# Conditioned network of recurrent, windowed-attention, global-attention and gated feed-forward blocks

A Trainium2 kernel in Tile, and a series of changes to it. Each change is traced through the code, then its result is given.

The network alternates three kinds of block: `even` (convolution, gated linear recurrence and windowed attention), `odd` (global attention) and `ffn`. Most large products run on TensorE in the form of `mm3`, three float32r products of hi and lo halves that `halves` makes with a ScalarE Copy and a subtraction. Weights are loaded by DMA into three `raw` slots, split into eight `whi` and eight `wlo` slots, and multiplied into PSUM tiles of tag `acc`; longer-lived activations share the 23 slots of `c3`. `ada_steps` is a generator whose steps `tick` mixes into other work, and `attention` runs scores ahead of transposes and value products. Tile orders the engines by tracked reads and writes, gives each tile its slot at its first write, and keeps instructions passed to `late` in program order.

## The inputs

The reference program's inputs, by name, type and shape:

~~~text
x: float32 [1, 512, 1024]
c: float32 [1, 1024]
ctx: float32 [1, 256, 1024]
c_ctx: float32 [1024]
w_ada: float32 [2, 1024, 9216]
b_ada: float32 [2, 9216]
norm_pre: float32 [2, 3, 1024]
norm_post: float32 [2, 3, 1024]
ffn_w_gate: float32 [2, 2, 1024, 2816]
ffn_w_up: float32 [2, 2, 1024, 2816]
ffn_w_down: float32 [2, 2, 2816, 1024]
even_w_in: float32 [1, 1024, 1792]
even_conv_w: float32 [1, 4, 512]
even_conv_b: float32 [1, 512]
lru_w_a: float32 [1, 2, 8, 64, 64]
lru_b_a: float32 [1, 2, 512]
lru_w_x: float32 [1, 2, 8, 64, 64]
lru_b_x: float32 [1, 2, 512]
lru_lambda: float32 [1, 2, 512]
attn_sink: float32 [1, 8]
even_w_out: float32 [1, 1024, 1024]
odd_w_in: float32 [1, 1024, 1536]
odd_q_norm: float32 [1, 128]
odd_k_norm: float32 [1, 128]
odd_w_out: float32 [1, 1024, 1024]
~~~

## The kernel

This version passes the check below. Parts that the changes do not touch are left out, as marked.

~~~python
import numpy as np
import concourse.bass as bass
import concourse.tile as tile
from concourse import mybir
F32 = mybir.dt.float32
F32R = mybir.dt.float32r
AF = mybir.ActivationFunctionType
ALU = mybir.AluOpType
AX = mybir.AxisListType
P = 128
D = 1024
KD = D // P
T = 512
CTX = 256
DFF = 2816
NF = DFF // P
EPS = 1e-6
CH = 384
class Net:
    STAG = 4
    def __init__(self, tc, a, out, stop=99):
        self.tc, self.nc, self.a, self.out, self.stop = tc, tc.nc, a, out, stop
    def run(self):
        tc = self.tc
        with tc.tile_pool(name="sb", bufs=1) as sb, \
             tc.tile_pool(name="dr", bufs=1, space=bass.MemoryType.DRAM) as self.dp:
# ... lines 27 to 34 left out
    def psum_pool(self, name):
        self.pools.append(self.tc.tile_pool(name=name, bufs=1, space=bass.MemoryType.PSUM, reuse_waits="tile"))
        return self.pools[-1].__enter__()
    def psum_phase(self, all=False):
        while len(self.pools) > (0 if all else 1):
            self.pools.pop().__exit__(None, None, None)
        self.nph = getattr(self, "nph", 0) + 1
        self.accs = 4 if all else 3
        self.pp = self.psum_pool(f"psum{self.nph}")
    def consts(self):
        nc, cp, a = self.nc, self.cp, self.a
        self.ident = cp.tile([P, P], F32, name="ident")
        nc.gpsimd.dma_start(self.ident, a["ident"])
        self.sc = cp.tile([P, KD, 32], F32, name="sc")
        nc.sync.dma_start(self.sc, a["cvec"])
        nc.scalar.activation(self.sc, self.sc, AF.Silu)
        self.mhalf = cp.tile([P, 8], F32, name="mhalf")
        nc.vector.memset(self.mhalf, -0.5)
        self.gpre = cp.tile([P, 6, KD], F32, name="gpre")
        nc.gpsimd.dma_start(self.gpre, a["gpre"])
        self.identr = cp.tile([P, P], F32R, name="identr")
# ... lines 56 to 58 left out
    def c3(self, shape, dt, name):
        return self.sb.tile(shape, dt, tag="c3", bufs=23, name=name)
    def late(self, ins):
        return self.tc.keep_in_program_order(ins)
    def ps(self, name):
        return self.pps.tile([P, 512], F32, tag="ps", bufs=2, name=name)
    def acc(self, name):
        return self.pp.tile([P, 1024], F32, tag="acc", bufs=self.accs, name=name)
    def ada(self, p):
        for _ in self.ada_steps(p):
            pass
    def tick(self, n=1):
        while n and self.bg:
            try:
                next(self.bg[0])
                n -= 1
            except StopIteration:
                self.bg.pop(0)
    def flush(self):
        self.tick(1 << 30)
    def ada_steps(self, p):
        nc, cp = self.nc, self.cp
        acc = self.adatile(f"ada{p}")
        for k in range(KD):
            raws = []
            for b in range(2):
                l, j = divmod(2 * p + b, 9)
                src, name = self.a["w_ada"][l, k * P:(k + 1) * P, j * D:(j + 1) * D], f"wa{p}_{k}{b}"
                if p > 2 or (p == 0 and k > 5):
                    for h in range(2):
                        if p == 0:
                            raws.append(self.c3([P, 512], F32, f"{name}{h}"))
                        else:
                            raws.append(self.ws.tile([P, 512], F32, tag=("whi", "wlo")[h], bufs=8, name=f"{name}{h}"))
                        ins = nc.sync.dma_start(raws[-1], src[:, h * 512:(h + 1) * 512])
                        if p == 0:
                            self.late(ins)
                    continue
                t = self.spare.pop(0) if self.spare else self.ws.tile([P, D], F32, tag="raw", bufs=3, name=name)
                ins = nc.sync.dma_start(t, src)
                if p == 0:
                    self.late(ins)
                raws += [t[:, 0:512], t[:, 512:]]
            for g in range(4):
                nc.tensor.matmul(acc[32 * g:32 * g + 32, :], lhsT=self.sc[:, k, :],
                                 rhs=raws[g], start=(k == 0), stop=(k == KD - 1), skip_group_check=True)
            yield
        adt = self.bp.tile([P, 2, 512], F32, tag="bu", bufs=2, name=f"adt{p}")
        rows, post = adt[:, 0], adt[:, 1]
        nc.sync.dma_start(rows, self.a["b_ada"][p])
        nc.vector.tensor_add(rows, acc, rows)
        kinds = [(2 * p + b) % 9 % 3 for b in range(2)]
        if any(k != 2 for k in kinds):
            tp = self.adatile(f"adt{p}")
            for q in range(4):
                nc.tensor.transpose(tp[:, q * P:(q + 1) * P], rows[:, q * P:(q + 1) * P], self.ident)
            cols = cp.tile([P, 4, 2, 4], F32, name=f"cols{p}")
            nc.vector.tensor_copy(cols, tp.rearrange("p (q g w) -> p g w q", q=4, g=4)[:, :, 0:2, :])
            for b in range(2):
# ... lines 118 to 121 left out
                elif kinds[b] == 1:
                    gs = cp.tile([P, 2, 2, 4], F32, name=f"gs{i}")
# ... lines 124 to 128 left out
        for b in range(2):
# ... lines 130 to 135 left out
            gd = self.dp.tile([2, D], F32, name=f"gd{i}")
# ... lines 137 to 140 left out
    def load_gate(self, i, ctx=True):
        g = []
        for v in range(2 if ctx else 1):
            t = self.bp.tile([P, D], F32, tag=f"G{v}", name=f"G{i}_{v}")
            self.nc.gpsimd.dma_start(t, self.growd[i][v:v + 1, :].to_broadcast([P, D]))
            g.append(t)
        return g
    def raw(self, src, name):
        t = self.ws.tile([P, src.shape[-1]], F32, tag="raw", bufs=3, name=name)
        self.nc.sync.dma_start(t, src)
        return t
    def weights(self, src, name):
        raw = self.raw(src, name)
        n = src.shape[-1]
        return [self.split(raw[:, i:min(i + 512, n)], f"{name}_{i}") for i in range(0, n, 512)]
    def wtile(self, s, n, name):
        return self.ws.tile([P, n], F32R, tag="w" + s, bufs=8, name=name + s)
    def split(self, src, name):
        hi, lo = (self.wtile(s, src.shape[-1], name) for s in ("hi", "lo"))
        self.halves(hi, lo, src)
        return hi, lo
    def halves(self, hi, lo, src, eng=None):
        self.nc.scalar.activation(hi, src, AF.Copy)
        (eng or self.nc.vector).tensor_sub(lo, src, hi.bitcast(F32))
    def mm3(self, out, ah, al, bh, bl, first, last):
        mm = self.nc.tensor.matmul
        mm(out, lhsT=ah, rhs=bh, start=first, stop=False)
        mm(out, lhsT=ah, rhs=bl, start=False, stop=False)
        mm(out, lhsT=al, rhs=bh, start=False, stop=last)
    def rms_r(self, ss, n, name):
        nc = self.nc
        v = self.bp.tile([P, 1], F32, tag="tiny", bufs=12, name=name + "v")
        nc.vector.tensor_scalar(v, ss, 1.0 / n, EPS, op0=ALU.mult, op1=ALU.add)
        r = self.bp.tile([P, 1], F32, tag="tiny", bufs=12, name=name + "r")
        nc.gpsimd.tensor_tensor(r, v, self.mhalf[:, 0:1], op=ALU.pow)
        return r
    def new_u(self, nm, sizes=(CH, CH)):
        return [[self.up.tile([P, KD, n], F32R, tag=f"u{c}{s}", name=f"u{nm}_{c}{s}") for s in "hl"]
                for c, n in enumerate(sizes)]
    def make_u(self, x, z, t, i_shift, u, c, j, sums, name, early=None):
# ... lines 181 to 190 left out
        else:
            ut = bp.tile([P, KD, P], F32, tag="bu", bufs=2, name=name + "ut")
# ... lines 193 to 206 left out
    def junk(self, name):
        return self.bp.tile([P, D], F32, tag="junk", bufs=1, name=name + "q")
    def normed(self, x, z, name):
        nc = self.nc
        ss = self.bp.tile([P, 1], F32, tag="tiny", bufs=12, name=name + "ss")
        nc.scalar.activation(self.junk(name) if x is z else z, x, AF.Square, accum_out=ss)
        r = self.rms_r(ss, D, name)
        nc.gpsimd.tensor_scalar(z, x, r[:, 0:1], 1.0, op0=ALU.mult, op1=ALU.mult)
    def turned(self, tp, z, h):
        for q in range(4):
            k = 4 * h + q
            self.nc.tensor.transpose(tp[:, q * P:(q + 1) * P], z[:, k * P:(k + 1) * P], self.ident)
        return tp
    class Sums:
        def __init__(self, net, u, n, nm):
            self.net, self.u, self.n, self.nm = net, u, n, nm
            self.first, self.parts = {}, []
        def prepare(self):
            nc = self.net.nc
            for j in range(self.n // P):
                self.first[j] = [self.net.c3([P, 4, P], F32, f"b{h}{j}_{self.nm}") for h in range(2)]
                for h in range(2):
                    hi, lo = (x[:, 4 * h:4 * h + 4, j * P:(j + 1) * P].bitcast(F32) for x in self.u[0])
                    nc.gpsimd.tensor_add(self.first[j][h], hi, lo)
# ... lines 231 to 240 left out
        def most(self):
            self.tt = [[[self.net.c3([P, 2, self.n], F32R, f"t{i}{e}{q}_{self.nm}") for q in range(2)] for e in "hl"] for i in range(3)]
            for j, xs in self.parts:
                js = slice(j * P, (j + 1) * P)
                for (hi, lo), x in zip(self.tt, xs):
                    for q in range(2):
                        self.net.halves(hi[q][:, :, js], lo[q][:, :, js], x[:, 2 * q:2 * q + 2])
        def last(self):
            for j, (_, x) in self.first.items():
                self.net.halves(*(self.u[1][e][:, 0:4, j * P:(j + 1) * P] for e in range(2)), x)
    def boundary(self, t, y, g, xsrc, xdst, nxt, name):
        nc, bp = self.nc, self.bp
        g = g[1 if t < 2 else 0]
        y1 = bp.tile([P, D], F32, tag="by", bufs=3, name=name + "y")
        junk = self.junk(name)
        cut = [slice(0, 512), slice(512, D)]
        ss = bp.tile([P, 2], F32, tag="ss", bufs=6, name=name + "s")
# ... lines 258 to 263 left out
        def rest():
            x = bp.tile([P, D], F32, tag="bx", bufs=2, name=name + "x")
# ... lines 266 to 274 left out
    def ffn(self, l, s, u, sums, tiles, gate, finish, hook=None, joint=False):
        nc = self.nc
        n = len(tiles[0]) * P
        hd = self.dp.tile([NF, P, 2 * n], F32, name=f"hd{l}{s}")
        h, w = {}, {}
        def weights(f):
            return [self.weights(self.a["wgu"][l, s, f, b], f"w{l}{s}{f}{b}") for b in range(2)]
        def products(f, c):
# ... lines 283 to 309 left out
        for c in range(1 if joint else 2):
            def lhs(k, c=c):
                t = self.c3([P, 2 * n if joint else n], F32, f"hr{l}{s}{c}_{k}")
                nc.sync.dma_start(t, hd[k] if joint else hd[k][:, c * n:(c + 1) * n])
                if not joint:
                    return self.hilo(t, f"hh{l}{s}{c}_{k}")
                hl = [self.c3([P, 2 * n], F32R, f"hh{l}{s}{e}_{k}") for e in "hl"]
                self.halves(*hl, t)
                return hl
            self.type2(f"d{l}{s}{c}", NF, lhs, 2 * m if joint else m,
                       lambda k: self.a["w_down"][l, s, k * P:(k + 1) * P, :],
                       lambda j, acc, c=c: finish(c + j // m, j % m, acc, g), hook=hook if c == 1 else None)
    def strassen(self, l, s, u, sums, n, hd, joint):
        nc = self.nc
# ... lines 324 to 327 left out
        def product(out, a, b, first):
            for k in range(4):
                ks = slice(k * P, (k + 1) * P)
                ah, al, bh, bl = a[0][:, ks], a[1][:, ks], b[0][k], b[1][k]
                mm = lambda x, y, **kw: nc.tensor.matmul(out, lhsT=x, rhs=y, skip_group_check=True, **kw)
                mm(ah, bh, start=first and k == 0, stop=False)
                mm(ah, bl, start=False, stop=False)
                mm(al, bh, start=False, stop=k == 3)
        def job(p, b, h):
            nm = f"{l}{s}{p}{b}"
            r1, r2 = (self.raw(self.a["wgu"][l, s, 2 * p + e, b], f"w{nm}{e}") for e in range(2))
            a11 = self.split(r1[:, 0:512], nm + "a11")
            a12 = self.split(r1[:, 512:], nm + "a12")
            a22 = self.split(r2[:, 512:], nm + "a22")
            x3, x4, x1, x2 = r1[:, 0:512], r1[:, 512:], r2[:, 0:512], r2[:, 512:]
            nc.vector.tensor_sub(x3, x1, x3)
            nc.vector.tensor_add(x1, x1, x2)
            nc.vector.tensor_add(x2, x3, x2)
            nc.vector.tensor_sub(x4, x4, x2)
            s1, s2, s4, s3 = (self.split(x, f"{nm}s{i}") for i, x in ((1, x1), (2, x2), (4, x4), (3, x3)))
            y, z, x, y2 = (self.pp.tile([P, 512], F32, tag=t, bufs=2, name=f"{t}{i}{nm}")[:, 0:n]
                           for i, t in enumerate(("py", "pz", "px", "py")))
            self.tick()
            cp = [self.c3([P, 2, n], F32, f"cp{nm}{i}") for i in range(2)]
            def copy(i, src):
                t = cp[i // 2][:, i % 2]
                nc.scalar.activation(t, src, AF.Copy)
                return t
            def out(f, c, acc, t):
                hc = h[f][:, c * n:(c + 1) * n]
                nc.vector.tensor_add(t, acc, t)
                if b == 0:
                    nc.scalar.activation(hc, t, AF.Silu)
                else:
                    nc.vector.tensor_mul(hc, t, hc)
            product(x, a11, b11, True)
            u1 = copy(0, x)
            product(y, a12, b21, True)
            out(0, 0, y, u1)
            product(z, s1, t1, True)
            u5 = copy(1, z)
            product(x, s2, t2, False)
# ... lines 370 to 385 left out
    def type2(self, nm, nk, lhs, nt, wsrc, finish, n=D, hook=None):
        nc = self.nc
        accs = [self.acc(f"{nm}a{j}") for j in range(nt)]
        last = []
        for k in range(nk):
            if k % 2 and self.later:
                self.later.pop(0)()
            if hook and k == nk // 2:
                hook()
            e = (k, self.weights(wsrc(k), f"{nm}w{k}"), lhs(k))
            self.rest()
            if k < nk - self.STAG:
                for j in range(nt):
                    self.t2mm(accs[j], e, j, nk, n)
            else:
                last.append(e)
        for j in range(nt):
            for half in [0, 512] if nt == 4 and j == 3 else [None]:
                for e in last:
                    self.t2mm(accs[j], e, j, nk, n, half)
            finish(j, accs[j])
    def rest(self):
        while self.rests:
            self.rests.pop(0)()
    def t2mm(self, acc, e, j, nk, n, half=None):
        mm = self.nc.tensor.matmul
        k, w, x = e
        js = slice(j * P, (j + 1) * P)
        for xi, ws in ((0, (0, 1)), (1, (0,))):
            for wi in ws:
                for h in range(0, n, 512) if half is None else [half]:
                    mm(acc[:, h:min(h + 512, n)], lhsT=x[xi][:, js], rhs=w[h // 512][wi], start=(k == 0 and xi == 0 and wi == 0),
                       stop=(k == nk - 1 and xi == 1))
    def type1(self, nm, src, nf, u, finish):
        for f0 in range(0, nf, 3):
            fs = range(f0, min(f0 + 3, nf))
            w = [self.weights(src(f), f"{nm}w{f}") for f in fs]
            self.rest()
            acc = [self.acc(f"{nm}a{f}") for f in fs]
            for c in range(2):
                for f in fs:
                    for k in range(KD):
                        ks = slice(k % 4 * P, (k % 4 + 1) * P)
                        wh, wl = w[f - f0][k // 4]
                        self.mm3(acc[f - f0][:, c * 512:c * 512 + CH], wh[:, ks], wl[:, ks],
                                 u[c][0][:, k, :], u[c][1][:, k, :], k == 0, k == KD - 1)
            for f in fs:
                finish(f, acc[f - f0])
    def hilo(self, src, name):
        n = src.shape[-1]
        t = self.c3([P, 2, n], F32R, name)
        self.nc.scalar.activation(t[:, 0], src, AF.Copy)
        self.nc.vector.tensor_sub(t[:, 1], src, t[:, 0].bitcast(F32))
        return t[:, 0], t[:, 1]
    def even_consts(self):
        nc, sb, a = self.nc, self.sb, self.a
        cw = sb.tile([P, 4, 5], F32, name="cw")
        self.late(nc.gpsimd.dma_start(cw, a["conv"]))
        gb = sb.tile([P, 16], F32, name="gb")
        self.late(nc.gpsimd.dma_start(gb, a["lrub"]))
        rope = self.c3([P, 2, 4, 64], F32, "rope")
        self.late(nc.gpsimd.dma_start(rope, a["rope_win"]))
        mask = self.c3([P, 2, P], F32, "mask")
        self.late(nc.gpsimd.dma_start(mask, a["mask"]))
        maskr = sb.tile([P, 2, P], F32R, name="maskr")
        nc.vector.tensor_copy(maskr, mask)
        sink = sb.tile([P, 8], F32, name="sink")
        self.late(nc.gpsimd.dma_start(sink, a["sink"].to_broadcast([P, 8])))
        nsink = sb.tile([P, 8], F32, name="nsink")
        nc.vector.tensor_scalar(nsink, sink, -1.0, None, op0=ALU.mult)
        self.ec = (cw, gb, rope, maskr, sink, nsink) + self.softplus8(a["lam"])
    def even(self, u, gate_i, finish):
        nc, sb, a = self.nc, self.sb, self.a
        cw, gb, rope, maskr, sink, nsink, nsp, psp = self.ec
        xc = []
        def conv(f, acc):
            xa = sb.tile([P, 774], F32, tag="by", bufs=3, name=f"xa{f}")
            for lo, hi in ((0, 2), (258, 261), (773, 774)):
                self.late(nc.gpsimd.memset(xa[:, lo:hi], 0.0))
            nc.scalar.activation(xa[:, 2:258], acc[:, 0:256], AF.Copy)
            nc.scalar.activation(xa[:, 261:389], acc[:, 256:384], AF.Copy)
            nc.scalar.activation(xa[:, 389:773], acc[:, 512:896], AF.Copy)
            x = self.c3([P, 768], F32, f"xc{f}")
            for t in range(4):
                for o, i, n in ((0, 0, 256), (256, 259, 512)):
                    if t == 0:
                        nc.vector.tensor_scalar(x[:, o:o + n], xa[:, i:i + n], cw[:, f, 0:1], cw[:, f, 4:5], op0=ALU.mult, op1=ALU.add)
                    else:
                        nc.vector.scalar_tensor_tensor(x[:, o:o + n], xa[:, i + t:i + t + n], cw[:, f, t:t + 1], x[:, o:o + n],
                                                       op0=ALU.mult, op1=ALU.add)
            xc.append(x)
        self.type1("xa", lambda f: a["wi1"][f], 4, u, conv)
        hs = [self.c3([P, 768], F32, f"hs{f}") for f in range(4)]
        def lru(f):
            gw = self.c3([P, 4, P], F32, f"gw{f}")
            self.late(nc.gpsimd.dma_start(gw, a["lruw"][f]))
            g = {}
            for d in range(2):
                for w in range(2):
                    acc = self.acc(f"lg{f}{d}{w}")
                    for c in range(2):
                        nc.tensor.matmul(acc[:, c * 512:c * 512 + CH], lhsT=gw[:, 2 * d + w, :],
                                         rhs=xc[f][:, c * CH:(c + 1) * CH], start=True, stop=True)
                    s = self.c3([P, 768], F32, f"lr{f}{d}{w}")
                    e = (d * 2 + w) * 4 + f
                    ins = nc.scalar.activation(s.rearrange("p (c n) -> p c n", c=2),
                                               acc.rearrange("p (c n) -> p c n", c=2)[:, :, 0:CH], AF.Sigmoid, bias=gb[:, e:e + 1])
                    if not g:
                        self.late(ins)
                    g[d, w] = s
            av, q = {}, {}
            for d in range(2):
                df = d * 4 + f
                av[d] = sb.tile([P, 768], F32, tag="bx", bufs=2, name=f"la{f}{d}")
                ins = nc.scalar.activation(av[d], g[d, 0], AF.Exp, scale=nsp[:, df:df + 1])
                if d == 0:
                    self.late(ins)
                nc.scalar.activation(g[d, 0], g[d, 0], AF.Tanh, scale=psp[:, df:df + 1])
                nc.gpsimd.tensor_mul(g[d, 1], g[d, 1], xc[f])
                q[d] = sb.tile([P, 768], F32, tag="by", bufs=3, name=f"lq{f}{d}")
                nc.vector.tensor_mul(q[d], av[d], av[d])
                nc.vector.scalar_tensor_tensor(g[d, 0], q[d], 1.0, g[d, 0], op0=ALU.add, op1=ALU.mult)
            for d in range(2):
                ins = nc.scalar.activation(g[d, 0], g[d, 0], AF.Sqrt)
                if d == 0:
                    self.late(ins)
                nc.vector.tensor_mul(g[d, 1], g[d, 1], g[d, 0])
            op = dict(op0=ALU.mult, op1=ALU.add)
            nc.vector.tensor_tensor_scan(hs[f], av[0], g[0, 1], 0.0, **op)
            rv = lambda x, lo, hi: x[:, lo:hi][:, ::-1]
            b, o = g[1, 1], q[1]
            nc.vector.tensor_tensor_scan(rv(o, 0, 256), rv(av[1], 0, 256), rv(b, 0, 256), 0.0, **op)
            nc.vector.tensor_tensor_scan(rv(o, 256, 768), rv(av[1], 256, 768), rv(b, 256, 768), o[:, 0:1], **op)
            nc.vector.tensor_add(hs[f], hs[f], o)
        ya = []
        def gate(f, acc):
            g = self.c3([P, 768], F32, f"ya{f}")
            nc.scalar.activation(g.rearrange("p (c n) -> p c n", c=2), acc.rearrange("p (c n) -> p c n", c=2)[:, :, 0:CH], AF.Copy)
            ya.append(g)
        for f in range(4):
            lru(f)
            self.type1(f"ga{f}", lambda _: a["wi1"][4 + f], 1, u, gate)
        kt = [[self.c3([P, 768], F32R, f"kt{s}{v}") for v in range(2)] for s in "hl"]
        qs, vs = {}, {}
        qst = {}
        def roped(src, t, name):
            nh = 10
            o = self.c3([P, nh * 64], F32, name)
            if t < 2:
                nc.scalar.activation(o, src, AF.Copy)
                return o
            t2 = self.c3([P, nh * 64], F32, name + "s")
            bc = lambda x: x.unsqueeze(1).to_broadcast([P, nh, x.shape[-1]])
            s3, o3 = src.rearrange("p (h d) -> p h d", h=nh), o.rearrange("p (h d) -> p h d", h=nh)
            t3 = t2.rearrange("p (h d) -> p h d", h=nh)
            nc.vector.tensor_mul(o3, s3, bc(rope[:, 0, t - 2, :]))
            nc.vector.tensor_mul(t3[:, :, 0::2], s3[:, :, 1::2], bc(rope[:, 1, t - 2, 0::2]))
            nc.vector.tensor_mul(t3[:, :, 1::2], s3[:, :, 0::2], bc(rope[:, 1, t - 2, 1::2]))
            nc.gpsimd.tensor_add(o, o, t2)
            return o
        def qkv(t, acc):
            qk = roped(acc[:, 0:640], t, f"qk{t}")
            q, k = qk[:, 0:512], qk[:, 512:640]
            qp = sb.tile([P, 8, 2, 64], F32R, tag="bu", bufs=2, name=f"qp{t}")
            q3 = q.rearrange("p (h d) -> p h d", h=8)
            nc.scalar.activation(qp[:, :, 0, :], q3, AF.Copy)
            nc.vector.tensor_sub(qp[:, :, 1, :], q3, qp[:, :, 0, :].bitcast(F32))
            kp = sb.tile([P, 2, 2, 2, 64], F32R, tag="bu", bufs=2, name=f"kp{t}")
            k3 = k.rearrange("p (h d) -> p h d", h=2)
            for e in range(2):
                nc.scalar.activation(kp[:, 0, :, e, :], k3, AF.Copy)
            for e in range(2):
                nc.vector.tensor_sub(kp[:, 1, :, e, :], k3, kp[:, 0, :, e, :].bitcast(F32))
            if t % 3 == 0:
                qst["v"] = self.c3([P, 3, 2, 2, 64], F32R, f"vt{t}")
                qst["q"] = sb.tile([P, 3, 8, P], F32R, tag=("u0h", "u0l")[t // 3], name=f"qt{t}")
            vt = qst["v"][:, t % 3]
            v3 = acc[:, 640:768].rearrange("p (h d) -> p h d", h=2)
            nc.scalar.activation(vt[:, :, 0, :], v3, AF.Copy)
            nc.vector.tensor_sub(vt[:, :, 1, :], v3, vt[:, :, 0, :].bitcast(F32))
            vs[t] = vt
            qt = qst["q"][:, t % 3]
            for h in range(2):
                tp = self.ps(f"qT{t}{h}").bitcast(F32R)
                for e in range(4):
                    nc.tensor.transpose(tp[:, e * P:(e + 1) * P], qp[:, 4 * h + e], self.identr)
                nc.scalar.activation(qt[:, 4 * h:4 * h + 4, :], tp.bitcast(F32), AF.Copy)
            qs[t] = qt
            tp = self.ps(f"kT{t}").bitcast(F32R)
            for e in range(4):
                nc.tensor.transpose(tp[:, e * P:(e + 1) * P], kp[:, e // 2, e % 2], self.identr)
            for s in range(2):
                for h in range(2):
                    o = (2 * s + h) * P
                    nc.scalar.activation(kt[s][h][:, t * P:(t + 1) * P], tp[:, o:o + P].bitcast(F32), AF.Copy)
        def gelu():
            for f in range(4):
                self.late(nc.scalar.activation(ya[f], ya[f], AF.Gelu_apprx_tanh))
                nc.vector.tensor_mul(ya[f], ya[f], hs[f])
        for c in range(2):
            if c == 1:
                gelu()
            self.type2(f"qkv{c}", KD, lambda k: (u[c][0][:, k, :], u[c][1][:, k, :]), 3,
                       lambda k: a["even_w_in"][k * P:(k + 1) * P, D:], lambda j, acc: qkv(3 * c + j, acc), n=768)
        ott = sb.tile([P, 2, 4, CH], F32, tag="u1l", name="ott")
        self.ptb = [sb.tile([P, 3, 2, 512], F32R, tag="u1h", name="ptb"), 0]
        self.attention([self.win_group(t, kv, qs[t], kt, vs, sink, nsink, maskr,
                                       ott[:, t // 3, :, (t % 3) * P:(t % 3 + 1) * P]) for t in (0, 2, 3, 4, 1, 5) for kv in range(2)], 1)
        g = self.load_gate(*gate_i)
        for c in range(2):
            def lhs(k, c=c):
                src = ya[k][:, c * CH:(c + 1) * CH] if k < 4 else ott[:, c, k - 4, :]
                return self.hilo(src, f"oh{c}{k}")
            self.type2(f"eo{c}", KD, lhs, 3, lambda k: a["even_w_out"][k * P:(k + 1) * P, :],
                       lambda j, acc, c=c: finish(c, j, acc, g))
    def softplus8(self, src):
        nc, sb = self.nc, self.sb
        new = lambda n: sb.tile([P, 8], F32, name="sp" + n)
        lam, ab, e, pl, mx, nsp, psp = (new(n) for n in ("l", "a", "e", "p", "m", "n", "o"))
        self.late(nc.gpsimd.dma_start(lam, src))
        nc.vector.tensor_scalar(mx, lam, -1.0, 0.0, op0=ALU.mult, op1=ALU.max)
        nc.vector.scalar_tensor_tensor(ab, mx, 2.0, lam, op0=ALU.mult, op1=ALU.add)
# ... lines 608 to 612 left out
        nc.vector.tensor_mul(s2, s, s)
        self.late(nc.vector.memset(pl, 1.0 / 17))
        for n in (15, 13, 11, 9, 7, 5, 3, 1):
            nc.vector.tensor_mul(pl, pl, s2)
# ... lines 617 to 622 left out
    def pt(self, tp):
        b, n = self.ptb
        self.ptb[1] = (n + 1) % 3
        self.nc.scalar.activation(b[:, n, 0], tp, AF.Copy)
        self.nc.vector.tensor_sub(b[:, n, 1], tp, b[:, n, 0].bitcast(F32))
        return b[:, n, 0], b[:, n, 1]
    def attention(self, groups, lag):
        self.psum_phase()
        self.adatile = lambda name: self.pp.tile([P, 512], F32, tag="b", bufs=1, name=name)
        ahead = [lambda G=G, g=g: G.scores(g) for G in groups for g in range(4)]
        for _ in range(6):
            ahead.pop(0)()
        due = []
        def values():
            G, i, p = due.pop(0)
            if i == 0:
                G.begin()
            G.pv(i, p)
            if i == len(G.keys) - 1:
                G.end()
        for cur in groups:
            for e in range(max(4, len(cur.keys))):
                if ahead and e < 4:
                    ahead.pop(0)()
                if e < len(cur.keys):
                    due.append((cur, e, cur.turn(e)))
                if len(due) > lag:
                    values()
                if e in (0,2,3):
                    self.tick()
        while due:
            values()
        self.flush()
        self.psum_phase()
        self.adatile = self.ps
    def win_group(self, t, kv, q, kt, vs, sink, nsink, maskr, ot):
# ... lines 659 to 672 left out
        sm = sb.tile([P, 3, 4], F32, tag="sm", bufs=3, name=f"sm{t}{kv}")
# ... lines 674 to 677 left out
        G = Group()
        G.keys = keys
        def scores(g):
            h = kv * 4 + g
            s = net.pp.tile([P, 1024], F32, tag="s", bufs=2, name=f"s{t}{h}")
# ... lines 683 to 689 left out
            mx = sb.tile([P, 1], F32, tag="mx", bufs=4, name=f"mx{t}{h}")
# ... lines 691 to 699 left out
        def begin():
            G.av = net.pp.tile([P, 512], F32, tag="av", bufs=1, name=f"av{t}{kv}")
        def turn(i):
            tp = net.ps(f"pT{t}{kv}{i}")
            for g in range(4):
                nc.tensor.transpose(tp[:, g * P:(g + 1) * P], pt[g][:, i * P:(i + 1) * P], net.ident)
            return net.pt(tp)
        def pv(i, p):
            ph, pl = p
            w = vs[keys[i]][:, kv].rearrange("p e d -> p (e d)")
            mm(G.av, lhsT=w, rhs=ph, start=(i == 0), stop=False)
            mm(G.av, lhsT=w, rhs=pl, start=False, stop=(i == nk - 1))
        def end():
            a4 = G.av.rearrange("p (g q) -> p g q", g=4)
            sh = sb.tile([P, 2, P], F32, tag="junk", bufs=1, name=f"sh{t}{kv}")
            for e in range(2):
                me, other = slice(64 * e, 64 * e + 64), slice(64 - 64 * e, 128 - 64 * e)
                nc.scalar.activation(sh[me], a4[other, e::2, :], AF.Copy)
                nc.vector.tensor_add(ot[me, 2 * kv:2 * kv + 2, :], a4[me, e::2, :], sh[me])
        G.scores, G.begin, G.turn, G.pv, G.end = scores, begin, turn, pv, end
        return G
    def odd_consts(self):
        nc, a = self.nc, self.a
        gains = self.c3([P, 4, P], F32, "gains")
        for i in range(4):
            self.late(nc.gpsimd.dma_start(gains[:, i, :], a["qkgain"][i:i + 1, :].to_broadcast([P, P])))
        tab = []
        for t in range(4):
            rope = self.c3([P, 2, P], F32, f"rope2{t}")
            self.late(nc.gpsimd.dma_start(rope, a["rope_glb"][t]))
            tb = self.c3([P, 2, 2, P], F32, f"tab{t}")
            for w in range(2):
                nc.gpsimd.tensor_mul(tb[:, w], rope, gains[:, 2 * w:2 * w + 2, :])
            tab.append(tb)
        self.oc = (gains, tab)
    def odd(self, u, gate_i, finish):
        nc, sb, a = self.nc, self.sb, self.a
        gains, tab = self.oc
        kt = [[self.c3([P, 768], F32R, f"okt{s}{v}") for v in range(2)] for s in "hl"]
        qs, vs, rq = {}, {}, {}
        qtt = []
        sc = 128 ** -0.5
        def rms(src, nh, name):
            sq = sb.tile([P, nh, P], F32, tag="bu", bufs=2, name=name + "q")
            nc.scalar.activation(sq, src, AF.Square)
            ss = sb.tile([P, nh], F32, tag=f"oss{nh}", bufs=2, name=name + "s")
            nc.vector.reduce_sum(ss, sq, axis=AX.X)
            nc.vector.tensor_scalar(ss, ss, 1.0 / P, EPS, op0=ALU.mult, op1=ALU.add)
            r = sb.tile([P, nh], F32, name=name + "r")
            nc.gpsimd.tensor_tensor(r, ss, self.mhalf[:, 0:nh], op=ALU.pow)
            return r
        def roped(s3, t, nh, w, name):
            o = sb.tile([P, nh, P], F32, tag="bx", bufs=2, name=name + "o")
            t2 = sb.tile([P, nh, P], F32, tag="by", bufs=3, name=name + "t")
            bc = lambda x: x.unsqueeze(1).to_broadcast([P, nh, x.shape[-1]])
            tb = tab[t - 2][:, w]
            nc.vector.tensor_mul(o, s3, bc(tb[:, 0, :]))
            nc.vector.tensor_mul(t2[:, :, 0::2], s3[:, :, 1::2], bc(tb[:, 1, 0::2]))
            nc.vector.tensor_mul(t2[:, :, 1::2], s3[:, :, 0::2], bc(tb[:, 1, 1::2]))
            nc.vector.tensor_add(o, o, t2)
            return o
        def kvf(t, acc):
            s3 = acc[:, 0:256].rearrange("p (h d) -> p h d", h=2)
            vs[t] = self.hilo(acc[:, 256:512], f"ov{t}")
            r = rms(s3, 2, f"ok{t}")
            if t < 2:
                o = sb.tile([P, 2, P], F32, tag="bx", bufs=2, name=f"ok{t}o")
                for h in range(2):
                    nc.vector.scalar_tensor_tensor(o[:, h, :], s3[:, h, :], r[:, h:h + 1], gains[:, 2, :], op0=ALU.mult, op1=ALU.mult)
            else:
                o = roped(s3, t, 2, 1, f"ok{t}")
                for h in range(2):
                    nc.vector.tensor_scalar(o[:, h, :], o[:, h, :], r[:, h:h + 1], None, op0=ALU.mult)
            tp = self.ps(f"okT{t}")
            for h in range(2):
                nc.tensor.transpose(tp[:, h * P:(h + 1) * P], o[:, h, :], self.ident)
            ks = slice(t * P, (t + 1) * P)
            for h in range(2):
                t3 = tp[:, h * P:(h + 1) * P]
                nc.scalar.activation(kt[0][h][:, ks], t3, AF.Copy)
                nc.vector.tensor_sub(kt[1][h][:, ks], t3, kt[0][h][:, ks].bitcast(F32))
        def qf(t, acc):
            s3 = acc.rearrange("p (h d) -> p h d", h=8)
            o = roped(s3, t, 8, 0, f"oq{t}")
            r = rms(s3, 8, f"oq{t}")
            rn = sb.tile([P, 2, 8], F32, name=f"orq{t}")
            for e in range(2):
                nc.vector.tensor_scalar(rn[:, e, :], r, (sc, -sc)[e], None, op0=ALU.mult)
            rq[t] = rn
            qt = []
            for s in range(2):
                i = 2 * (t - 2) + s
                if i % 3 == 0:
                    qtt.append(sb.tile([P, 3, 8, P], F32R, tag=("u0h", "u0l", "u1h")[i // 3], name=f"oqt{i}"))
                qt.append(qtt[i // 3][:, i % 3])
            for h in range(2):
                tp = self.ps(f"oqT{t}{h}")
                for e in range(4):
                    nc.tensor.transpose(tp[:, e * P:(e + 1) * P], o[:, 4 * h + e, :], self.ident)
                hs = slice(4 * h, 4 * h + 4)
                t3 = tp.rearrange("p (h n) -> p h n", h=4)
                nc.scalar.activation(qt[0][:, hs, :], t3, AF.Copy)
                nc.vector.tensor_sub(qt[1][:, hs, :], t3, qt[0][:, hs, :].bitcast(F32))
            qs[t] = qt
        for kind, c in ("kv", 0), ("kv", 1), ("q", 0), ("q", 1):
            x0 = 2 if kind == "q" and c == 0 else 0
            lhs = lambda k: (u[c][0][:, k, x0 * P:], u[c][1][:, k, x0 * P:])
            cols = slice(0, D) if kind == "q" else slice(D, D + 512)
            fin = qf if kind == "q" else kvf
            self.type2(f"o{kind}{c}", KD, lhs, 3 - x0, lambda k: a["odd_w_in"][k * P:(k + 1) * P, cols],
                       lambda j, acc: fin(3 * c + x0 + j, acc), n=cols.stop - cols.start)
        self.ptb = [sb.tile([P, 3, 2, 512], F32R, tag="u1l", name="optb"), 0]
        ots = [[self.c3([P, 2, 2 * P], F32, f"oot{c}{i}") for i in range(4)] for c in range(2)]
        self.attention([self.glb_group(t, kv, qs[t], rq[t], kt, vs, ots[(t - 2) // 2], t % 2) for t in range(2, 6) for kv in range(2)], 2)
        g = self.load_gate(*gate_i)
        for c in range(2):
            self.type2(f"oo{c}", KD, lambda k: self.hilo(ots[c][k // 2][:, k % 2, :], f"ooh{c}{k}"), 2,
                       lambda k: a["odd_w_out"][k * P:(k + 1) * P, :], lambda j, acc: finish(c, j, acc, g))
    def glb_group(self, t, kv, q, rn, kt, vs, ot, j):
        nc, sb = self.nc, self.sb
        den = sb.tile([P, 3, 4], F32, tag="sm", bufs=3, name=f"osm{t}{kv}")[:, 0]
        net, pt = self, []
        class Group:
            keys = list(range(6))
        G = Group()
        def scores(g):
            h = kv * 4 + g
            s = net.pp.tile([P, 1024], F32, tag="s", bufs=2, name=f"os{t}{h}")
            for c in range(2):
                ks = slice(c * CH, (c + 1) * CH)
                net.mm3(s[:, c * 512:c * 512 + CH], q[0][:, h, :], q[1][:, h, :], kt[0][kv][:, ks], kt[1][kv][:, ks], True, True)
            s3 = s.rearrange("p (c n) -> p c n", c=2)[:, :, 0:CH]
            mx = sb.tile([P, 1], F32, tag="mx", bufs=4, name=f"omx{t}{h}")
            nc.vector.reduce_max(mx, s3, axis=AX.XY)
            nm = sb.tile([P, 1], F32, tag="onm", bufs=4, name=f"onm{t}{h}")
            nc.vector.tensor_mul(nm, mx, rn[:, 1, h:h + 1])
            pr = net.c3([P, 768], F32, f"op{t}{h}")
            nc.scalar.activation(pr.rearrange("p (c n) -> p c n", c=2), s3, AF.Exp, scale=rn[:, 0, h:h + 1], bias=nm,
                                 accum_out=den[:, g:g + 1])
            nc.vector.reciprocal(den[:, g:g + 1], den[:, g:g + 1])
            nc.gpsimd.tensor_scalar(pr, pr, den[:, g:g + 1], 1.0, op0=ALU.mult, op1=ALU.mult)
            pt.append(pr)
        def begin():
            G.av = net.pp.tile([P, 512], F32, tag="av", bufs=1, name=f"oav{t}{kv}")
        def turn(i):
            tp = net.ps(f"opT{t}{kv}{i}")
            for g in range(4):
                nc.tensor.transpose(tp[:, g * P:(g + 1) * P], pt[g][:, i * P:(i + 1) * P], net.ident)
            return net.pt(tp)
        def pv(i, p):
            ph, pl = p
            vh, vl = (v[:, kv * P:(kv + 1) * P] for v in vs[i])
            net.mm3(G.av, vh, vl, ph, pl, i == 0, i == 5)
        def end():
            a3 = G.av.rearrange("p (g q) -> p g q", g=4)
            for i in range(2):
                nc.scalar.activation(ot[2 * kv + i][:, :, j * P:(j + 1) * P], a3[:, 2 * i:2 * i + 2, :], AF.Copy)
        G.scores, G.begin, G.turn, G.pv, G.end = scores, begin, turn, pv, end
        return G
    def body(self):
# ... lines 860 to 863 left out
        self.spare = [self.sb.tile([P, D], F32, tag=t, bufs=b, name=f"spare{t}{i}") for t, b in (("bx", 2), ("bu", 2), ("G0", 1), ("G1", 1))
# ... lines 865 to 870 left out
        zs = [self.bp.tile([P, D], F32, tag="by", bufs=3, name=f"z0_{t}") for t in range(3)]
# ... lines 872 to 883 left out
        def second(t):
            z = self.bp.tile([P, D], F32, tag="by" if t == 2 else "bx", bufs=3 if t == 2 else 2, name=f"z0_{t + 3}")
            self.late(nc.sync.dma_start(z, src0(t + 3)))
            self.make_u(z, z, t + 3, 0, u, 1, t, sums, f"i{t + 3}")
# ... lines 888 to 892 left out
        for s in range(6):
# ... lines 894 to 899 left out
            else:
                un = self.new_u(f"{s + 1}", (CH, CH) if s < 4 else (256, 256))
                sn = self.Sums(self, un, un[0][0].shape[-1], f"{s + 1}") if s not in (0, 3) else None
                xd = self.dp.tile([6 * P, D], F32, name=f"xd{s}")
                dst = lambda t, xd=xd: xd[t * P:(t + 1) * P, :]
            def fin(c, j, acc, g, s=s, un=un, sn=sn, xsrc=xsrc, dst=dst):
                t = tl[s][c][j]
                nxt = None
                if un is not None:
                    c2, j2 = next((c2, m.index(t)) for c2, m in enumerate(tl[s + 1]) if t in m) if s != 3 else divmod(t, 3)
                    nxt = (9 * ((s + 1) // 3) + 3 * ((s + 1) % 3), un, c2, j2, sn)
                rest = self.boundary(t, acc, g, xsrc, dst, nxt, f"b{s}_{t}")
                self.later.append(rest) if c == 0 and un is not None else rest()
                if sn is not None and (c, j) == (0, len(tl[s][0]) - 1):
                    self.later.append(sn.prepare)
# ... lines 915 to 978 left out
def kernel(**inputs):
# ... lines 980 to 983 left out
    for name, a in lay({k: np.asarray(v) for k, v in inputs.items()}).items():
        arrays[f"in_{name}_dram"] = a
        args[name] = nc.dram_tensor(f"in_{name}_dram", a.shape, mybir.dt.from_np(a.dtype), kind="ExternalInput").ap()
    out = nc.dram_tensor("out_0_dram", (T, D), F32, kind="ExternalOutput").ap()
# ... lines 988 to 992 left out
~~~

## The check

Each version is built for the chip and then run in the instruction-level simulator with its race detector on. The run must end, and the outputs must be finite and agree with the reference within bounds. A version can fail by a data race (a PSUM bank conflict among them), a semaphore race, a deadlock, NaN or inf, wrong values, a read of memory that it has not written, or a refusal by the build. The simulator fills memory that was never written with NaN and refuses most reads of bytes that still belong to an earlier tile. Tile gives a tile its slot at its first write; tiles of one tag take their slots in the order in which the code first writes them, while other ready work may be reordered; a deadlock over slots is found when the kernel is built.

## Change 1, to the kernel above

~~~diff
--- before.py
+++ after.py
@@ -457,7 +457,11 @@
     def even(self, u, gate_i, finish):
         nc, sb, a = self.nc, self.sb, self.a
         cw, gb, rope, maskr, sink, nsink, nsp, psp = self.ec
-        xc = []
+        xc, xhl = [], []
+        def split_x(f):
+            xhl.append([sb.tile([P, 768], F32R, tag=t, bufs=2 if t == "bu" else 1, name=f"xc{f}{s}")
+                        for s, t in zip("hl", (("bu", "bu"), ("G0", "G1"))[f % 2])])
+            self.halves(*xhl[f], xc[f])
         def conv(f, acc):
             xa = sb.tile([P, 774], F32, tag="by", bufs=3, name=f"xa{f}")
             for lo, hi in ((0, 2), (258, 261), (773, 774)):
@@ -474,18 +478,29 @@
                         nc.vector.scalar_tensor_tensor(x[:, o:o + n], xa[:, i + t:i + t + n], cw[:, f, t:t + 1], x[:, o:o + n],
                                                        op0=ALU.mult, op1=ALU.add)
             xc.append(x)
+            xhl.append([sb.tile([P, 768], F32R, tag=t, bufs=2 if t == "bu" else 1, name=f"xc{f}{s}")
+                        for s, t in zip("hl", (("bu", "bu"), ("G0", "G1"))[f % 2])])
+            self.halves(*xhl[f], x)
+        gws = []
+        def gate_weights(f):
+            gw = self.c3([P, 4, P], F32, f"gw{f}")
+            self.late(nc.gpsimd.dma_start(gw, a["lruw"][f]))
+            gws.append(self.split(gw.rearrange("p e n -> p (e n)"), f"gw{f}"))
+        gate_weights(0)
         self.type1("xa", lambda f: a["wi1"][f], 4, u, conv)
         hs = [self.c3([P, 768], F32, f"hs{f}") for f in range(4)]
         def lru(f):
-            gw = self.c3([P, 4, P], F32, f"gw{f}")
-            self.late(nc.gpsimd.dma_start(gw, a["lruw"][f]))
+            gh, gl = gws.pop()
+            xh, xl = xhl[f]
             g = {}
             for d in range(2):
                 for w in range(2):
                     acc = self.acc(f"lg{f}{d}{w}")
+                    e = 2 * d + w
                     for c in range(2):
-                        nc.tensor.matmul(acc[:, c * 512:c * 512 + CH], lhsT=gw[:, 2 * d + w, :],
-                                         rhs=xc[f][:, c * CH:(c + 1) * CH], start=True, stop=True)
+                        cs = slice(c * CH, (c + 1) * CH)
+                        self.mm3(acc[:, c * 512:c * 512 + CH], gh[:, e * P:(e + 1) * P], gl[:, e * P:(e + 1) * P],
+                                 xh[:, cs], xl[:, cs], True, True)
                     s = self.c3([P, 768], F32, f"lr{f}{d}{w}")
                     e = (d * 2 + w) * 4 + f
                     ins = nc.scalar.activation(s.rearrange("p (c n) -> p c n", c=2),
@@ -493,18 +508,26 @@
                     if not g:
                         self.late(ins)
                     g[d, w] = s
-            av, q = {}, {}
+            if f < 3:
+                gate_weights(f + 1)
+            if f < 2:
+                split_x(f + 2)
+            yield
+            hs[f] = self.c3([P, 768], F32, f"hs{f}")
+            av, q = {}, {0: hs[f]}
             for d in range(2):
                 df = d * 4 + f
-                av[d] = sb.tile([P, 768], F32, tag="bx", bufs=2, name=f"la{f}{d}")
+                av[d] = self.c3([P, 768], F32, f"la{f}{d}") if f % 2 else sb.tile([P, 768], F32, tag="bx", bufs=2, name=f"la{f}{d}")
                 ins = nc.scalar.activation(av[d], g[d, 0], AF.Exp, scale=nsp[:, df:df + 1])
                 if d == 0:
                     self.late(ins)
                 nc.scalar.activation(g[d, 0], g[d, 0], AF.Tanh, scale=psp[:, df:df + 1])
                 nc.gpsimd.tensor_mul(g[d, 1], g[d, 1], xc[f])
-                q[d] = sb.tile([P, 768], F32, tag="by", bufs=3, name=f"lq{f}{d}")
+                if d:
+                    q[d] = sb.tile([P, 768], F32, tag="by", bufs=3, name=f"lq{f}{d}")
                 nc.vector.tensor_mul(q[d], av[d], av[d])
                 nc.vector.scalar_tensor_tensor(g[d, 0], q[d], 1.0, g[d, 0], op0=ALU.add, op1=ALU.mult)
+            yield
             for d in range(2):
                 ins = nc.scalar.activation(g[d, 0], g[d, 0], AF.Sqrt)
                 if d == 0:
@@ -522,9 +545,15 @@
             g = self.c3([P, 768], F32, f"ya{f}")
             nc.scalar.activation(g.rearrange("p (c n) -> p c n", c=2), acc.rearrange("p (c n) -> p c n", c=2)[:, :, 0:CH], AF.Copy)
             ya.append(g)
-        for f in range(4):
-            lru(f)
-            self.type1(f"ga{f}", lambda _: a["wi1"][4 + f], 1, u, gate)
+        steps = [lru(f) for f in range(4)]
+        for e in (0, 2):
+            for _ in range(2):
+                for f in (e, e + 1):
+                    next(steps[f])
+            for f in (e, e + 1):
+                self.type1(f"ga{f}", lambda _: a["wi1"][4 + f], 1, u, gate)
+            for f in (e, e + 1):
+                next(steps[f], None)
         kt = [[self.c3([P, 768], F32R, f"kt{s}{v}") for v in range(2)] for s in "hl"]
         qs, vs = {}, {}
         qst = {}
~~~

`even` now feeds the gate products hi/lo halves of `xc` and of the gate weights through `mm3`, and `lru` becomes a generator stepped in pairs. Two things are to be checked: whether the `bu`, `G0` and `G1` tiles that `conv` and `split_x` write for f = 2 and 3 can get their slots, and whether `xhl[f]` in `lru` holds the finished halves of `xc[f]`.

`conv` runs for f = 0 to 3 inside `type1`, before any `lru`, and each run calls `self.halves(*xhl[f], x)`. f = 0 fills both `bu` slots, f = 1 takes `G0` and `G1`, and f = 2 needs `bu` again. `xc0h` is last read by the products of `lg011`, the fourth accumulator of `lru(0)`. The two one-bank `ps` tiles leave six of PSUM's eight banks, so the two-bank `acc` has three slots. `lg000`, `lg001` and `lg010` hold them until Sigmoids read them. The first Sigmoid is under `self.late`, so it stays behind the last earlier Copy, the one into `xc3h`; the next two write `c3` tiles that come after its own. The Copy waits for `G0`, `G0` for the products of `lru(1)` that read `xc1h`, those for `lg011`, which comes before them in `acc`, `lg011` for `acc`, and `acc` for a Sigmoid behind that Copy. The circle is closed.

`xhl[f]` does name the halves of `xc[f]`. `split_x(f + 2)` appends a surplus pair and rewrites `xhl[f + 2]` with equal values; the surplus tiles are never written and take no slot. The values are right, but the build stops at the circle.

Verdict: it deadlocks.

Result: the version deadlocked.

~~~text
DeadlockException: Deadlock detected!
Tile ga3w0_6200 (needed by I-6201, InstDMACopy from kernel.py::150) is waiting for a slot of tag 'raw' of pool 'sb' (bufs=3); all of that tag's slots are held by ga0w0_5895, ga1w0_5956, ga2w0_6139.
Tile xc2h_5688 (needed by I-5690, InstActivation from kernel.py::163) is waiting for a slot of tag 'bu' of pool 'sb' (bufs=2); all of that tag's slots are held by xc0h_5648, xc0l_5649.
Tile lg011_5802 (needed by I-5803, InstMatmult from kernel.py::167) is waiting for a slot of tag 'acc' of pool 'psum3' (bufs=3); all of that tag's slots are held by lg000_5775, lg001_5784, lg010_5793.
Tile xc3h_5767 (needed by I-5769, InstActivation from kernel.py::163) is waiting for a slot of tag 'G0' of pool 'sb' (bufs=1); all of that tag's slots are held by xc1h_5668.
[cut]
~~~

## Change 2, to the kernel above

~~~diff
--- before.py
+++ after.py
@@ -741,9 +741,9 @@
         sc = 128 ** -0.5
         def rms(src, nh, name):
             sq = sb.tile([P, nh, P], F32, tag="bu", bufs=2, name=name + "q")
-            nc.scalar.activation(sq, src, AF.Square)
             ss = sb.tile([P, nh], F32, tag=f"oss{nh}", bufs=2, name=name + "s")
-            nc.vector.reduce_sum(ss, sq, axis=AX.X)
+            for h in range(nh):
+                nc.scalar.activation(sq[:, h], src[:, h], AF.Square, accum_out=ss[:, h:h + 1])
             nc.vector.tensor_scalar(ss, ss, 1.0 / P, EPS, op0=ALU.mult, op1=ALU.add)
             r = sb.tile([P, nh], F32, name=name + "r")
             nc.gpsimd.tensor_tensor(r, ss, self.mhalf[:, 0:nh], op=ALU.pow)
@@ -788,9 +788,9 @@
             rq[t] = rn
             qt = []
             for s in range(2):
-                i = 2 * (t - 2) + s
+                i = (2 * (t - 3) if t > 2 else 6) + s
                 if i % 3 == 0:
-                    qtt.append(sb.tile([P, 3, 8, P], F32R, tag=("u0h", "u0l", "u1h")[i // 3], name=f"oqt{i}"))
+                    qtt.append(sb.tile([P, 3, 8, P], F32R, tag=("u1h", "u1l", "u0h")[i // 3], name=f"oqt{i}"))
                 qt.append(qtt[i // 3][:, i % 3])
             for h in range(2):
                 tp = self.ps(f"oqT{t}{h}")
@@ -801,16 +801,16 @@
                 nc.scalar.activation(qt[0][:, hs, :], t3, AF.Copy)
                 nc.vector.tensor_sub(qt[1][:, hs, :], t3, qt[0][:, hs, :].bitcast(F32))
             qs[t] = qt
-        for kind, c in ("kv", 0), ("kv", 1), ("q", 0), ("q", 1):
+        for kind, c in ("kv", 0), ("kv", 1), ("q", 1), ("q", 0):
             x0 = 2 if kind == "q" and c == 0 else 0
             lhs = lambda k: (u[c][0][:, k, x0 * P:], u[c][1][:, k, x0 * P:])
             cols = slice(0, D) if kind == "q" else slice(D, D + 512)
             fin = qf if kind == "q" else kvf
             self.type2(f"o{kind}{c}", KD, lhs, 3 - x0, lambda k: a["odd_w_in"][k * P:(k + 1) * P, cols],
                        lambda j, acc: fin(3 * c + x0 + j, acc), n=cols.stop - cols.start)
-        self.ptb = [sb.tile([P, 3, 2, 512], F32R, tag="u1l", name="optb"), 0]
+        self.ptb = [sb.tile([P, 3, 2, 512], F32R, tag="u0l", name="optb"), 0]
         ots = [[self.c3([P, 2, 2 * P], F32, f"oot{c}{i}") for i in range(4)] for c in range(2)]
-        self.attention([self.glb_group(t, kv, qs[t], rq[t], kt, vs, ots[(t - 2) // 2], t % 2) for t in range(2, 6) for kv in range(2)], 2)
+        self.attention([self.glb_group(t, kv, qs[t], rq[t], kt, vs, ots[(t - 2) // 2], t % 2) for t in (3, 4, 5, 2) for kv in range(2)], 2)
         g = self.load_gate(*gate_i)
         for c in range(2):
             self.type2(f"oo{c}", KD, lambda k: self.hilo(ots[c][k // 2][:, k % 2, :], f"ooh{c}{k}"), 2,
~~~

In `odd`, `rms` sums squares per head with `accum_out`, the q blocks run c = 1 first, and the q tiles, `optb` and attention groups are reassigned to match. Two things are to be checked: whether the `u1h` and `u1l` tiles `qf` writes can get their slots while `oq1` still has products reading `u[1]`, and whether every column of `ss` is written before `tensor_scalar` reads it.

`new_u` puts `u[1]` under `u1h` and `u1l`. `type2` calls `qf(3)` before j = 1 and 2 multiply their last four k; those matmuls already hold accumulators and weights and read nothing `qf` writes. They finish, and the q tiles get their slots. In `rms`, `for h in range(nh)` writes every column of `ss`, and Tile orders `tensor_scalar` after the writes.

The group order (3, 4, 5, 2) decides in `c3`. Six scores run ahead, four more per group, and with lag 2 the `end` of t = 4, kv = 0 follows score 20, in the second turn of kv = 1. Live then are `kt` 4 (t = 2 still needs both heads), `vs` 6, `oot00` to `oot03` 4, and `op44` to `op47` plus `op50` to `op53` 8: 22. `oot10` takes slot 23, and `oot11` waits.

So `oav40` stays half unread in the only `av` slot, and kv = 1 cannot begin `pv`. Its turns 0 to 2 fill the three parts of `self.ptb`, turns 3 and 4 both `ps` slots, and turn 5 waits. `op44` to `op47` need turn 5 before release, so `oot11` never gets a slot.

Verdict: it deadlocks.

Result: the version deadlocked.

~~~text
DeadlockException: Deadlock detected!
Tile b4_4x_21673 (needed by I-21674, InstDMACopy from kernel.py::266) is waiting for a slot of tag 'bx' of pool 'sb' (bufs=2); all of that tag's slots are held by b4_2x_21434, b4_3x_21518.
Tile oot11_19949 (needed by I-20603, InstActivation from kernel.py::856) is waiting for a slot of tag 'c3' of pool 'sb' (bufs=23); all of that tag's slots are held by okth0_19050, okth1_19051, oktl0_19052, oktl1_19053, oot00_19944, oot01_19945, oot02_19946, oot03_19947, oot10_19948, op44_20281, op45_20319, op46_20376, op47_20413, op50_20440, op51_20478, op52_20551, op53_20588, ov0_19153, ov1_19185, ov2_19217, ov3_19341, ov4_19378, ov5_19415.
Tile oav41_20626 (needed by I-20627, InstMatmult from kernel.py::167) is waiting for a slot of tag 'av' of pool 'psum10' (bufs=1); all of that tag's slots are held by oav40_20451.
[cut]
~~~

## Change 3, to the kernel above

~~~diff
--- before.py
+++ after.py
@@ -457,7 +457,11 @@
     def even(self, u, gate_i, finish):
         nc, sb, a = self.nc, self.sb, self.a
         cw, gb, rope, maskr, sink, nsink, nsp, psp = self.ec
-        xc = []
+        xc, xhl = [], []
+        def split_x(f):
+            xhl.append([sb.tile([P, 768], F32R, tag=t, bufs=2 if t == "bu" else 1, name=f"xc{f}{s}")
+                        for s, t in zip("hl", (("bu", "bu"), ("G0", "G1"))[f % 2])])
+            self.halves(*xhl[f], xc[f])
         def conv(f, acc):
             xa = sb.tile([P, 774], F32, tag="by", bufs=3, name=f"xa{f}")
             for lo, hi in ((0, 2), (258, 261), (773, 774)):
@@ -474,18 +478,27 @@
                         nc.vector.scalar_tensor_tensor(x[:, o:o + n], xa[:, i + t:i + t + n], cw[:, f, t:t + 1], x[:, o:o + n],
                                                        op0=ALU.mult, op1=ALU.add)
             xc.append(x)
+            if f == 0:
+                gate_weights(0)
+            if f < 2:
+                split_x(f)
+        gws = []
+        def gate_weights(f):
+            gws.extend(self.weights(a["lruw"][f].rearrange("p e n -> p (e n)"), f"gw{f}"))
         self.type1("xa", lambda f: a["wi1"][f], 4, u, conv)
-        hs = [self.c3([P, 768], F32, f"hs{f}") for f in range(4)]
+        hs = {}
         def lru(f):
-            gw = self.c3([P, 4, P], F32, f"gw{f}")
-            self.late(nc.gpsimd.dma_start(gw, a["lruw"][f]))
+            gh, gl = gws.pop()
+            xh, xl = xhl[f]
             g = {}
             for d in range(2):
                 for w in range(2):
                     acc = self.acc(f"lg{f}{d}{w}")
+                    e = 2 * d + w
                     for c in range(2):
-                        nc.tensor.matmul(acc[:, c * 512:c * 512 + CH], lhsT=gw[:, 2 * d + w, :],
-                                         rhs=xc[f][:, c * CH:(c + 1) * CH], start=True, stop=True)
+                        cs = slice(c * CH, (c + 1) * CH)
+                        self.mm3(acc[:, c * 512:c * 512 + CH], gh[:, e * P:(e + 1) * P], gl[:, e * P:(e + 1) * P],
+                                 xh[:, cs], xl[:, cs], True, True)
                     s = self.c3([P, 768], F32, f"lr{f}{d}{w}")
                     e = (d * 2 + w) * 4 + f
                     ins = nc.scalar.activation(s.rearrange("p (c n) -> p c n", c=2),
@@ -493,18 +506,26 @@
                     if not g:
                         self.late(ins)
                     g[d, w] = s
-            av, q = {}, {}
+            if f < 3:
+                gate_weights(f + 1)
+            if f < 2:
+                split_x(f + 2)
+            yield
+            hs[f] = self.c3([P, 768], F32, f"hs{f}")
+            av, q = {}, {0: hs[f]}
             for d in range(2):
                 df = d * 4 + f
-                av[d] = sb.tile([P, 768], F32, tag="bx", bufs=2, name=f"la{f}{d}")
+                av[d] = self.c3([P, 768], F32, f"la{f}{d}") if f % 2 else sb.tile([P, 768], F32, tag="bx", bufs=2, name=f"la{f}{d}")
                 ins = nc.scalar.activation(av[d], g[d, 0], AF.Exp, scale=nsp[:, df:df + 1])
                 if d == 0:
                     self.late(ins)
                 nc.scalar.activation(g[d, 0], g[d, 0], AF.Tanh, scale=psp[:, df:df + 1])
                 nc.gpsimd.tensor_mul(g[d, 1], g[d, 1], xc[f])
-                q[d] = sb.tile([P, 768], F32, tag="by", bufs=3, name=f"lq{f}{d}")
+                if d:
+                    q[d] = sb.tile([P, 768], F32, tag="by", bufs=3, name=f"lq{f}{d}")
                 nc.vector.tensor_mul(q[d], av[d], av[d])
                 nc.vector.scalar_tensor_tensor(g[d, 0], q[d], 1.0, g[d, 0], op0=ALU.add, op1=ALU.mult)
+            yield
             for d in range(2):
                 ins = nc.scalar.activation(g[d, 0], g[d, 0], AF.Sqrt)
                 if d == 0:
@@ -522,9 +543,15 @@
             g = self.c3([P, 768], F32, f"ya{f}")
             nc.scalar.activation(g.rearrange("p (c n) -> p c n", c=2), acc.rearrange("p (c n) -> p c n", c=2)[:, :, 0:CH], AF.Copy)
             ya.append(g)
-        for f in range(4):
-            lru(f)
-            self.type1(f"ga{f}", lambda _: a["wi1"][4 + f], 1, u, gate)
+        steps = [lru(f) for f in range(4)]
+        for e in (0, 2):
+            for _ in range(2):
+                for f in (e, e + 1):
+                    next(steps[f])
+            for f in (e, e + 1):
+                self.type1(f"ga{f}", lambda _: a["wi1"][4 + f], 1, u, gate)
+            for f in (e, e + 1):
+                next(steps[f], None)
         kt = [[self.c3([P, 768], F32R, f"kt{s}{v}") for v in range(2)] for s in "hl"]
         qs, vs = {}, {}
         qst = {}
~~~

`even` now splits `xc` and the gate weights into hi/lo halves for `mm3`, loads gate weights through `weights`, and steps `lru` as a generator in pairs. Two things are to be checked: whether each `bu`, `G0` and `G1` tile that `split_x` writes follows the last read of its slot's previous tile, and whether the `c3` tiles live across two interleaved `lru` steps fit in 23 slots.

`conv` calls `split_x` only for f = 0, which takes both `bu` slots, and f = 1, which takes `G0` and `G1`. `split_x(2)` stands in `lru(0)` after all four accumulators have read `xhl[0]`, and `split_x(3)` stands at the same point in `lru(1)`. The Sigmoid that `late` pins precedes the Copy of `split_x(f + 2)` in program order, so the `acc` slots turn over, the products finish, and the Copy waits only on earlier code. Each reused tile follows its slot's last read.

In the first pair `c3` holds `rope`, `xc` of f = 2 and 3, eight `lr` tiles, two `hs`, two `la` of the odd f and two `ya`: 17. In the second, the first pair's last steps, which stand earlier in the code, have freed the `lr` and `la` tiles that they read. At `ya3` the live tiles are `rope`, four `hs`, four `ya`, eight `lr` and two `la`: 19, within 23. The even f's `la` pair fits `bx` (two slots), and one `lq` per f fits `by` (three). `q[0]` is `hs[f]`, whose square is read before the scan overwrites it.

Verdict: it passes the check.

Result: the version passed the check.

## Change 4, to the kernel above

~~~diff
--- before.py
+++ after.py
@@ -84,15 +84,10 @@
             for b in range(2):
                 l, j = divmod(2 * p + b, 9)
                 src, name = self.a["w_ada"][l, k * P:(k + 1) * P, j * D:(j + 1) * D], f"wa{p}_{k}{b}"
-                if p > 2 or (p == 0 and k > 5):
+                if p == 0 and k > 5:
                     for h in range(2):
-                        if p == 0:
-                            raws.append(self.c3([P, 512], F32, f"{name}{h}"))
-                        else:
-                            raws.append(self.ws.tile([P, 512], F32, tag=("whi", "wlo")[h], bufs=8, name=f"{name}{h}"))
-                        ins = nc.sync.dma_start(raws[-1], src[:, h * 512:(h + 1) * 512])
-                        if p == 0:
-                            self.late(ins)
+                        raws.append(self.c3([P, 512], F32, f"{name}{h}"))
+                        self.late(nc.sync.dma_start(raws[-1], src[:, h * 512:(h + 1) * 512]))
                     continue
                 t = self.spare.pop(0) if self.spare else self.ws.tile([P, D], F32, tag="raw", bufs=3, name=name)
                 ins = nc.sync.dma_start(t, src)
@@ -340,10 +335,10 @@
             a12 = self.split(r1[:, 512:], nm + "a12")
             a22 = self.split(r2[:, 512:], nm + "a22")
             x3, x4, x1, x2 = r1[:, 0:512], r1[:, 512:], r2[:, 0:512], r2[:, 512:]
-            nc.vector.tensor_sub(x3, x1, x3)
-            nc.vector.tensor_add(x1, x1, x2)
-            nc.vector.tensor_add(x2, x3, x2)
-            nc.vector.tensor_sub(x4, x4, x2)
+            nc.gpsimd.tensor_sub(x3, x1, x3)
+            nc.gpsimd.tensor_add(x1, x1, x2)
+            nc.gpsimd.tensor_add(x2, x3, x2)
+            nc.gpsimd.tensor_sub(x4, x4, x2)
             s1, s2, s4, s3 = (self.split(x, f"{nm}s{i}") for i, x in ((1, x1), (2, x2), (4, x4), (3, x3)))
             y, z, x, y2 = (self.pp.tile([P, 512], F32, tag=t, bufs=2, name=f"{t}{i}{nm}")[:, 0:n]
                            for i, t in enumerate(("py", "pz", "px", "py")))
@@ -578,15 +573,14 @@
                 for h in range(2):
                     o = (2 * s + h) * P
                     nc.scalar.activation(kt[s][h][:, t * P:(t + 1) * P], tp[:, o:o + P].bitcast(F32), AF.Copy)
-        def gelu():
-            for f in range(4):
-                self.late(nc.scalar.activation(ya[f], ya[f], AF.Gelu_apprx_tanh))
-                nc.vector.tensor_mul(ya[f], ya[f], hs[f])
         for c in range(2):
-            if c == 1:
-                gelu()
             self.type2(f"qkv{c}", KD, lambda k: (u[c][0][:, k, :], u[c][1][:, k, :]), 3,
                        lambda k: a["even_w_in"][k * P:(k + 1) * P, D:], lambda j, acc: qkv(3 * c + j, acc), n=768)
+        for f in range(4):
+            ins = nc.scalar.activation(ya[f], ya[f], AF.Gelu_apprx_tanh)
+            if f == 0:
+                self.late(ins)
+            nc.vector.tensor_mul(ya[f], ya[f], hs[f])
         ott = sb.tile([P, 2, 4, CH], F32, tag="u1l", name="ott")
         self.ptb = [sb.tile([P, 3, 2, 512], F32R, tag="u1h", name="ptb"), 0]
         self.attention([self.win_group(t, kv, qs[t], kt, vs, sink, nsink, maskr,
~~~

Ada weights for p > 2 now load into whole `raw` tiles, four elementwise operations in `job` move to GpSimd, and the gelu follows both qkv blocks. Two things are to be checked: whether the three `raw` slots serve `ada_steps` and the weight loads around each `tick` without a circular wait, and whether the `c3` slots suffice with `hs` kept live through the second qkv block.

For p > 2 each step of `ada_steps` writes two `raw` tiles and reads both in its four matmuls before `yield`. In `job`, every split and in-place update of `r1` and `r2` stands before `self.tick()`, so a step's tiles wait only for reads in earlier code, and the products after the tick need no `raw` slot. Inside `attention` the printed turns load no weights; the ada accumulator has its own slot `b`, and `flush()` ends the steps before `eo` loads weights. No wait points forward. The halves enter `raws` in the same order. The four GpSimd operations touch SBUF alone, keep their operands and order, and each core works on its own partitions.

During the second qkv block `c3` holds `hs` 4, `ya` 4, `kt` 4, the two `vt` tiles and `rope`: 15. Each `roped` call adds two, so even three tiles in flight make 21, under 23. The gelu loop then reads `ya` and `hs`, both finished earlier, and its multiplications, which release `hs`, stand before `attention` in the code. Its pinned first activation waits only on preceding work, and `eo` reads `ya` afterwards.

Verdict: it passes the check.

Result: the version passed the check.

## Change 5, to the kernel above

~~~diff
--- before.py
+++ after.py
@@ -457,7 +457,11 @@
     def even(self, u, gate_i, finish):
         nc, sb, a = self.nc, self.sb, self.a
         cw, gb, rope, maskr, sink, nsink, nsp, psp = self.ec
-        xc = []
+        xc, xhl = [], []
+        def split_x(f):
+            xhl.append([sb.tile([P, 768], F32R, tag=t, bufs=2 if t == "bu" else 1, name=f"xc{f}{s}")
+                        for s, t in zip("hl", (("bu", "bu"), ("G0", "G1"))[f % 2])])
+            self.halves(*xhl[f], xc[f])
         def conv(f, acc):
             xa = sb.tile([P, 774], F32, tag="by", bufs=3, name=f"xa{f}")
             for lo, hi in ((0, 2), (258, 261), (773, 774)):
@@ -474,18 +478,29 @@
                         nc.vector.scalar_tensor_tensor(x[:, o:o + n], xa[:, i + t:i + t + n], cw[:, f, t:t + 1], x[:, o:o + n],
                                                        op0=ALU.mult, op1=ALU.add)
             xc.append(x)
+            xhl.append([sb.tile([P, 768], F32R, tag=t, bufs=2 if t == "bu" else 1, name=f"xc{f}{s}")
+                        for s, t in zip("hl", (("bu", "bu"), ("G0", "G1"))[f % 2])])
+            self.halves(*xhl[f], x)
+        gws = []
+        def gate_weights(f):
+            gw = self.c3([P, 4, P], F32, f"gw{f}")
+            self.late(nc.gpsimd.dma_start(gw, a["lruw"][f]))
+            gws.append(self.split(gw.rearrange("p e n -> p (e n)"), f"gw{f}"))
+        gate_weights(0)
         self.type1("xa", lambda f: a["wi1"][f], 4, u, conv)
         hs = [self.c3([P, 768], F32, f"hs{f}") for f in range(4)]
         def lru(f):
-            gw = self.c3([P, 4, P], F32, f"gw{f}")
-            self.late(nc.gpsimd.dma_start(gw, a["lruw"][f]))
+            gh, gl = gws.pop()
+            xh, xl = xhl[f]
             g = {}
             for d in range(2):
                 for w in range(2):
                     acc = self.acc(f"lg{f}{d}{w}")
+                    e = 2 * d + w
                     for c in range(2):
-                        nc.tensor.matmul(acc[:, c * 512:c * 512 + CH], lhsT=gw[:, 2 * d + w, :],
-                                         rhs=xc[f][:, c * CH:(c + 1) * CH], start=True, stop=True)
+                        cs = slice(c * CH, (c + 1) * CH)
+                        self.mm3(acc[:, c * 512:c * 512 + CH], gh[:, e * P:(e + 1) * P], gl[:, e * P:(e + 1) * P],
+                                 xh[:, cs], xl[:, cs], True, True)
                     s = self.c3([P, 768], F32, f"lr{f}{d}{w}")
                     e = (d * 2 + w) * 4 + f
                     ins = nc.scalar.activation(s.rearrange("p (c n) -> p c n", c=2),
@@ -493,6 +508,8 @@
                     if not g:
                         self.late(ins)
                     g[d, w] = s
+            if f < 3:
+                gate_weights(f + 1)
             av, q = {}, {}
             for d in range(2):
                 df = d * 4 + f
~~~

`conv` now splits each `xc` into hi/lo tiles, and `lru` uses `mm3` with gate weights split one step ahead, the first before `type1`. Two things are to be checked: whether `gw0`, held in `whi` and `wlo` through the `xa` call, leaves enough slots for its weights, and whether the `bu`, `G0` and `G1` tiles of f = 2 and 3 can get slots before `lru` runs.

`gate_weights(0)` splits a 512-wide tile into one `whi` and one `wlo`, held until `lru(0)`. The first `xa` group has three weights of two halves, so six more: 7 of 8. When the group's matmuls end, its six are freed for the fourth weight. This place holds.

`conv` also runs `self.halves(*xhl[f], x)` for all four f before `lru` begins; `split_x` is defined but never called. f = 0 fills `bu`, f = 1 fills `G0` and `G1`, and f = 2 must take `bu` from `xc0h` and `xc0l`, which `lru(0)` reads through its fourth accumulator `lg011`. `acc` has three slots, since two-bank tiles share eight banks with two `ps` banks, and `lg000`, `lg001`, `lg010` hold them.

The Sigmoid of `lg000` is pinned by `self.late` behind the Copy into `xc3h`; the following Sigmoids write later `c3` tiles and cannot go before it. That Copy needs `xc1h` released from `G0`, the release needs the products of `lru(1)`, their accumulators come after `lg011`, `lg011` needs an `acc` slot, and the slot needs the pinned Sigmoid. No member can move, and `xc2h`, which needs `xc0h` out of `bu`, waits on `lg011` behind the same circle.

Verdict: it deadlocks.

Result: the version deadlocked.

~~~text
DeadlockException: Deadlock detected!
Tile ga3w0_6208 (needed by I-6209, InstDMACopy from kernel.py::150) is waiting for a slot of tag 'raw' of pool 'sb' (bufs=3); all of that tag's slots are held by ga0w0_5839, ga1w0_5964, ga2w0_6089.
Tile xc2h_5688 (needed by I-5690, InstActivation from kernel.py::163) is waiting for a slot of tag 'bu' of pool 'sb' (bufs=2); all of that tag's slots are held by xc0h_5648, xc0l_5649.
Tile lg011_5802 (needed by I-5803, InstMatmult from kernel.py::167) is waiting for a slot of tag 'acc' of pool 'psum3' (bufs=3); all of that tag's slots are held by lg000_5775, lg001_5784, lg010_5793.
Tile xc3h_5767 (needed by I-5769, InstActivation from kernel.py::163) is waiting for a slot of tag 'G0' of pool 'sb' (bufs=1); all of that tag's slots are held by xc1h_5668.
[cut]
~~~
